# A change to a kernel

A Trainium2 kernel in Tile. Each change is traced through the code before it is run; then its result is given, and at the end why.

## The inputs

From the reference program:

~~~python
D_MODEL = 1024
BATCH = 1
SEQ = 256
DEPTH = 1
GRID_W = 64
CTX_LEN = 256
RET_HEADS = 8
RET_QK_DIM = 64
RET_V_DIM = 128
RET_QK_WIDTH = RET_HEADS * RET_QK_DIM
RET_V_WIDTH = RET_HEADS * RET_V_DIM
CHUNK = 128
ROPE_BASE = 10000.0
FOURIER_GROUPS = 4
FOURIER_GROUP_DIM = 128
FOURIER_WIDTH = FOURIER_GROUPS * FOURIER_GROUP_DIM
Q_OFF = 0
K_OFF = Q_OFF + RET_QK_WIDTH
V_OFF = K_OFF + RET_QK_WIDTH
G_OFF = V_OFF + RET_V_WIDTH
F_OFF = G_OFF + RET_V_WIDTH
IN_COLS = F_OFF + FOURIER_WIDTH
N_BRANCHES = 2
FFN_DIM = 2816
CONV_W = 3
N_MOD = 6
EPS = 1e-6
CHUNK_2 = 64
RMS_EPS = 1e-6
RW_HEADS = 8
RW_HEAD_DIM = 64
RW_WIDTH = RW_HEADS * RW_HEAD_DIM
RW_DECAY_LORA = 64
RW_AAA_LORA = 64
RW_GATE_LORA = 128
RW_GN_EPS = 64e-5
ML_HEADS = 4
ML_HEAD_DIM = 128
ML_WIDTH = ML_HEADS * ML_HEAD_DIM
ML_CONV = 4
ML_NORM_EPS = 1e-5
N_BRANCH = 2
PEER_HEADS = 8
PEER_KEYS = 128
PEER_EXPERTS = PEER_KEYS * PEER_KEYS
PEER_QDIM = 256
PEER_HALF = PEER_QDIM // 2
PEER_TOPK = 16
def setup_inputs(seed=0):
    out = dict(first_inputs(seed))
    for name, value in second_inputs(seed + 1).items():
        if name != "x":
            out[name + "_2"] = value
    return out
def setup_inputs(seed=0):
    import zlib
    import numpy as np
    out = dict(_drawn_inputs(seed))
    spreads = {}
    factors = {'b_mod': 2.731,
     'b_branch_gate': 36.556,
     'conv_b': 6.423,
     'norm1_g_2': 2.767,
     'rw_a0_2': 3.164,
     'rw_k_k_2': 64.0,
     'rw_k_a_2': 4.749,
     'rw_gn_w_2': 41.584,
     'rw_gn_b_2': 41.92,
     'ml_conv_q_b_2': 59.304,
     'ml_conv_k_b_2': 63.312,
     'ml_b_i_2': 64.0,
     'ml_norm_w_2': 39.84,
     'gate_b_2': 7.488,
     'norm2_g_2': 25.536,
     'final_g_2': 7.718}
    for name, (base, spread) in spreads.items():
        noise = np.random.default_rng([zlib.crc32(name.encode()), seed]).standard_normal(out[name].shape)
        drawn = base * np.exp(spread * noise) if base else spread * noise
        out[name] = __import__('jax').numpy.asarray(drawn.astype(out[name].dtype))
    for name, factor in factors.items():
        out[name] = (out[name] * factor).astype(out[name].dtype)
    return out
~~~

## The kernel

This version passes the check below. Parts that the changes do not touch are left out, as marked.

~~~python
import math
from contextlib import ExitStack
import numpy as np
import concourse.bass as bass
import concourse.tile as tile
from concourse import mybir
from concourse._compat import with_exitstack
F32 = mybir.dt.float32
F32R = mybir.dt.float32r
BF16 = mybir.dt.bfloat16
U32 = mybir.dt.uint32
AF = mybir.ActivationFunctionType
ALU = mybir.AluOpType
AX = mybir.AxisListType
PSUM = bass.MemoryType.PSUM
P = 128
T = 256
D = 1024
KT = D // P
NB = T // P
RH = 8
FFN = 2816
NUP = 11
TOPK = 16
PH = 8
START = "ssssmqmfmqmxnlnnn" + "f" + "hssss" + "c" + "qfqfqf"
NUPS = (11, 11, 11, 11)
BESIDE = (("v", 1), ("o", 1), ("q", 1), ("k", 1), ("g0", 2), ("g1", 2), ("g2", 1), ("g3", 1))
EPS = 1e-6
def _blob(parts):
    cols, off, arrs = {}, 0, []
    for name, a in parts:
        a = np.asarray(a, np.float32)
        full = np.zeros((P, int(np.prod(a.shape[1:]))), np.float32)
        full[: a.shape[0]] = a.reshape(a.shape[0], -1)
        cols[name] = (off, a.shape)
        off += full.shape[1]
        arrs.append(full)
    return np.ascontiguousarray(np.concatenate(arrs, axis=1)), cols
def _consts1():
    p = np.arange(P)
    t = np.arange(T)
    inv = (np.float32(10000.0) ** (-np.arange(16, dtype=np.float32) / np.float32(16))).astype(np.float32)
    row = (t // 64).astype(np.float32)
    col = (t % 64).astype(np.float32)
    ang = np.concatenate([row[:, None] * inv, col[:, None] * inv], axis=-1).astype(np.float32)
    cos = np.cos(ang).astype(np.float32).T[p % 32]
    sin = np.sin(ang).astype(np.float32).T[p % 32]
    rot = np.zeros((P, P), np.float32)
    for m in range(P):
        if m % 64 < 32:
            rot[m + 32, m] = -1.0
        else:
            rot[m - 32, m] = 1.0
    al = 2 * np.pi * np.outer(t, t) / T
# ... lines 56 to 59 left out
    _DFT = np.ascontiguousarray(np.concatenate([dl[:P], dl[P:], dd], axis=1).astype(np.float32))
    c = np.arange(384)[None, :] - 128 - p[:, None]
    return [
        ("rot", rot), ("cos", cos), ("sin", sin),
        ("toepa", np.maximum(c, 0)), ("toepb", np.maximum(-c, 0)),
        ("ip1", np.tile(t + 1, (P, 1))), ("rev", np.tile(T - t, (P, 1))),
    ]
def _consts2():
# ... lines 68 to 88 left out
    return [
# ... lines 90 to 94 left out
        ("reset", np.tile((t % 64 != 0), (P, 1))),
        ("causal", p[:, None] <= p[None, :]),
    ]
def _cols(v):
    return np.asarray(v).reshape(-1, P).T
# ... lines 100 to 112 left out
def _vec2(i):
    g = lambda n: i[n + "_2"][0]
    parts = [
        ("n1g", _cols(g("norm1_g"))), ("mu", _cols(g("rw_mu"))), ("w0", _cols(g("rw_w0"))),
        ("a0", _cols(g("rw_a0"))), ("kk", _cols(g("rw_k_k"))), ("ka", _cols(g("rw_k_a"))),
        ("rk", _cols(g("rw_r_k").reshape(-1))), ("gnw", _cols(g("rw_gn_w"))), ("gnb", _cols(g("rw_gn_b"))),
        ("cqw", np.stack([_cols(g("ml_conv_q_w")[j]) for j in range(4)], axis=1)), ("cqb", _cols(g("ml_conv_q_b"))),
        ("ckw", np.stack([_cols(g("ml_conv_k_w")[j]) for j in range(4)], axis=1)), ("ckb", _cols(g("ml_conv_k_b"))),
        ("mnw", _cols(g("ml_norm_w"))), ("gb", _cols(g("gate_b"))), ("n2g", _cols(g("norm2_g"))),
        ("bi", g("ml_b_i").reshape(4, 1)), ("bf", g("ml_b_f").reshape(4, 1)),
    ]
    return parts
def _chunks(w, width=512):
    k, n = w.shape
    return np.ascontiguousarray(w.reshape(k // P, P, n // width, width).transpose(2, 1, 0, 3))
def _layout(i):
# ... lines 129 to 132 left out
    io = np.ascontiguousarray(np.stack([np.eye(P), np.ones((P, P)), np.ones((P, P)), np.tile(np.arange(P), (P, 1))], axis=1).astype(np.float32))
# ... lines 134 to 158 left out
def pulls(work, n):
    def f():
        for _ in range(n):
            next(work, None)
    return f
class _Slots:
    def __init__(self, pool, classes):
        self.pool = pool
        self.classes = sorted(classes)
        self.free_ = {c: [f"s{c}_{i}" for i in range(n)] for c, n in classes}
        self.at = {}
    def __call__(self, shape, name, dt=F32):
        n = int(np.prod(shape[1:])) * 4
        c = next(c for c, _ in self.classes if c >= n)
        tag = self.free_[c].pop(0)
        t = self.pool.tile(shape, dt, tag=tag, name=name)
        self.at[name] = (c, tag)
        return t
    def free(self, *names):
        for n in names:
            c, tag = self.at.pop(n)
            self.free_[c].append(tag)
class _Builder:
    def __init__(self, tc, a, v1c, v2c, out, dbg):
        self.tc, self.nc, self.a, self.out, self.dbg = tc, tc.nc, a, out, dbg
        self.v1c, self.v2c = v1c, v2c
        self.busy = False
        self.ahead = []
    def dump(self, name, ap):
        if self.dbg is not None and name in self.dbg:
            self.nc.sync.dma_start(self.dbg[name], ap)
    def ps(self, name, dt=F32):
        return self.pp.tile([P, 512], dt, tag="b", name=name, bufs=4)
    def psd(self, name):
        return self.pp.tile([P, 512], F32, tag="d", name=name, bufs=4)
    def tmp(self, shape, name, dt=F32):
        n = int(np.prod(shape[1:]))
        tag, bufs = next(x[1:] for x in ((64, "t0", 8), (256, "t1", 6), (512, "t2", 4)) if x[0] >= n)
        return self.tp.tile(shape, dt, tag=tag, name=name, bufs=bufs)
    def split(self, src, h, l):
        self.nc.scalar.copy(h, src)
        self.nc.vector.tensor_sub(l, src, h.bitcast(F32))
    def weights(self, src, n=512, kts=2):
        nc = self.nc
        w = kts * n
        v = lambda t: t[:, :w].rearrange("p (k n) -> p k n", k=kts)
        wf = v(self.wp.tile([P, 1024], F32, tag="wf", name="wf", bufs=4))
        wh = v(self.wp.tile([P, 1024], F32R, tag="wh", name="wh", bufs=3))
        wl = v(self.wp.tile([P, 1024], F32R, tag="wl", name="wl", bufs=3))
        nc.sync.dma_start(wf, src)
        self.split(wf, wh, wl)
        return wh, wl
    def mm_b(self, ps, w, xs, k0, kts, c0, start, stop, n=P):
        nc, (xh, xl), (wh, wl) = self.nc, xs, w
        for k in range(kts):
            s, e = start and k == 0, stop and k == kts - 1
            p, q = wh[:, k, c0:c0 + n], wl[:, k, c0:c0 + n]
            nc.tensor.matmul(ps, p, xh[:, k0 + k, :], start=s, stop=False, skip_group_check=True)
            nc.tensor.matmul(ps, p, xl[:, k0 + k, :], start=False, stop=False, skip_group_check=True)
            nc.tensor.matmul(ps, q, xh[:, k0 + k, :], start=False, stop=e, skip_group_check=True)
    def mm_a(self, ps, w, xs, k0, kts, b, n, start, stop):
        nc, (xh, xl), (wh, wl) = self.nc, xs, w
        for k in range(kts):
            s, e = start and k == 0, stop and k == kts - 1
            x, y = xh[:, k0 + k, b * P:(b + 1) * P], xl[:, k0 + k, b * P:(b + 1) * P]
            nc.tensor.matmul(ps, x, wh[:, k, :n], start=s, stop=False)
            nc.tensor.matmul(ps, x, wl[:, k, :n], start=False, stop=False)
            nc.tensor.matmul(ps, y, wh[:, k, :n], start=False, stop=e)
    def lin(self, src, kts, n, bs=(), as_=(), beside=None):
        for _ in self.lin_units(src, kts, n, bs, as_, beside):
            pass
    def lin_units(self, src, kts, n, bs=(), as_=(), beside=None):
# ... lines 231 to 233 left out
        for k0 in range(0, kts, st):
# ... lines 235 to 241 left out
            for (x, _), pl in zip(as_, pa):
                for b in range(NB):
                    self.mm_a(pl[b][:, :n], w, x, k0, st, b, n, s, e)
            yield
        for (_, f), pl in zip(bs, pb):
            for i, ps in enumerate(pl):
                f(ps, 2 * i)
        for (_, f), pl in zip(as_, pa):
            for b, ps in enumerate(pl):
                f(ps[:, :n], b)
    def squares(self, xt, w=None, last=0, warm=False):
# ... lines 253 to 265 left out
    def rstd(self, xt, w=None, eps=None, sums=None):
        nc = self.nc
        if sums is None:
            sums = self.squares(xt, w, warm=w is not None)
        for _ in sums:
            pass
        ps = self.pss
        r = self.tmp([P, T], "rstd")
        nc.scalar.activation(r, ps[:, :T], AF.Sqrt, bias=self.eps if eps is None else eps, scale=1.0 / D)
        nc.vector.reciprocal(r, r)
        return r
    def norming(self, xt, r, mul, add, h, l):
        nc = self.nc
        for k in range(KT):
            t = self.tmp([P, T], "nt")
            nc.vector.scalar_tensor_tensor(t, xt[:, k], mul[:, k:k + 1], r, op0=ALU.mult, op1=ALU.mult)
            if add is None:
                self.split(t, h[:, k], l[:, k])
            else:
                s = add[:, k:k + 1]
                nc.scalar.activation(h[:, k], t, AF.Identity, bias=s)
                nc.vector.scalar_tensor_tensor(l[:, k], t, s, h[:, k].bitcast(F32), op0=ALU.add, op1=ALU.subtract)
            yield
    def normed(self, xt, r, mul, add):
        h, l = (self.hp.tile([P, KT, T], F32R, tag=i, name="hx" + i) for i in "hl")
        return (h, l), self.norming(xt, r, mul, add, h, l)
    def blob(self, src, cols, name, tag, width, queue=None):
        t = self.cp.tile([P, width], F32, tag=tag, name=name)
        (queue or self.nc.sync).dma_start(t[:, :src.shape[1]], src)
        def get(n):
            o, shp = cols[n]
            w = int(np.prod(shp[1:]))
            ap = t[:shp[0], o:o + w]
            if len(shp) == 3:
                ap = ap.rearrange("p (a b) -> p a b", a=shp[1])
            return ap
        return get
    def rope(self, dst, scale):
        nc = self.nc
        def consume(ps, n0):
            s = self.tmp([P, 2, T], "rs")
            nc.scalar.activation(s, ps, AF.Copy, scale=scale)
            pr = self.ps("psr").rearrange("p (a t) -> p a t", a=2)
            for i in range(2):
                nc.tensor.matmul(pr[:, i], self.C1("rot"), s[:, i], start=True, stop=True)
            u = self.tmp([P, 2, T], "ru")
            nc.vector.tensor_mul(u, pr, self.C1("sin")[:, None, :].to_broadcast([P, 2, T]))
            d = dst[:, n0:n0 + 2]
            nc.vector.tensor_mul(d, s, self.C1("cos")[:, None, :].to_broadcast([P, 2, T]))
            nc.vector.tensor_add(d, d, u)
        return consume
    def block1(self, xt):
        nc, tc, a, S = self.nc, self.tc, self.a, self.S
        V = self.V1
        xct = S([P, KT, T], "xct")
        ident, ones = self.ident, self.ones
        cp = self.cp
        cs = cp.tile([P, KT, 2], F32, name="cs")
        nc.scalar.activation(cs, V("cv"), AF.Silu)
        mod = cp.tile([P, 48], F32, name="mod")
        modc = cp.tile([P, 16], F32, name="modc")
        def mod_load(j, k0):
            wf = self.wp.tile([P, 1024], F32, tag="wf", name="wf", bufs=4).rearrange("p (k n) -> p k n", k=2)
            nc.sync.dma_start(wf, a["wmod"][j][:, k0:k0 + 2])
            return wf
        csh = cp.tile([P, KT, 2], F32R, name="csh")
        csl = cp.tile([P, KT, 2], F32R, name="csl")
# ... lines 333 to 377 left out
        m1 = cp.tile([P, 2, KT], F32, name="m1")
        def scales(j):
            js = slice(4 * j, 4 * j + 4)
            for i, m in enumerate((mod, modc)):
                nc.vector.scalar_tensor_tensor(m1[:, i, js], m[:, 8 + 4 * j:12 + 4 * j], 1.0, V("n1w")[:, js], op0=ALU.add, op1=ALU.mult)
# ... lines 383 to 385 left out
        lgp = cp.tile([P, 2, 4], F32, name="lgp")
        lgr = cp.tile([P, 2, 8], F32, name="lgr")
# ... lines 388 to 393 left out
        wctx = cp.tile([P, 2, 2, 8], F32, name="wctx")
# ... lines 395 to 398 left out
        self.fc = fc = cp.tile([P, KT], F32, name="fc")
# ... lines 400 to 408 left out
        hx, soon = self.normed(xt, r, m1[:, 0], mod[:, 0:8])
        qt = S([P, 4, T], "qt")
        f = S([P, 2, 512], "f")
        def fcopy(ps, b):
            nc.scalar.copy(f[:, b], ps)
# ... lines 414 to 433 left out
        def kctx(ps, b):
            ps = ps.rearrange("p (h d) -> p h d", h=8)
            for i in range(2):
                nc.vector.tensor_mul(kw[:, i, b].rearrange("p (h d) -> p h d", h=8), ps,
                                     wctx[:, i, b, :, None].to_broadcast([P, 8, 64]))
        units = iter(range(1000))
        def beside():
            n = next(units)
            if n < 12 or n % 2 == 0:
                next(rest, None)
# ... lines 444 to 448 left out
            def copy_to(dst, j=j):
                def f(ps, b):
                    nc.scalar.copy(dst[:, b, j * 512:(j + 1) * 512], ps)
                return f
# ... lines 453 to 467 left out
        stat = cp.tile([P, 2, RH, 2], F32, name="stat")
        o = S([P, 2, D], "o")
        for h in range(RH):
            rows = slice(64 * (h % 2), 64 * (h % 2) + 64)
            if h % 2 == 0:
                qd = self.tmp([P, 2, T], "qd")
                for i, n in enumerate(("ip1", "rev")):
                    nc.scalar.activation(qd[:, i], C(n), AF.Exp, scale=lgp[:, i, h // 2:h // 2 + 1])
                    nc.vector.tensor_mul(qd[:, i], qd[:, i], qt[:, h // 2])
# ... lines 477 to 479 left out
            nc.scalar.activation(e, e, AF.Exp)
            nc.vector.tensor_add(e[:, 128:256], e[:, 128:256], ident)
            ps = self.ps("pssc").rearrange("p (a t) -> p a t", a=2)
            pt = self.tmp([P, 2, T], "pt")
# ... lines 484 to 493 left out
            for b in range(2):
                bs = self.tmp([P, 6], "bs")
                nc.vector.bn_stats(bs, po[:, b * P:(b + 1) * P])
                nc.vector.bn_aggr(stat[:, b, h], bs)
            nc.scalar.copy(o[:, :, h * P:(h + 1) * P], po[:, :256].rearrange("p (b e) -> p b e", b=2))
        self.dump("o", o)
        gs = S([P, 2, D], "gs")
        for j in range(2):
            def silu(ps, b, j=j):
                nc.scalar.activation(gs[:, b, j * 512:(j + 1) * 512], ps, AF.Silu)
            self.lin(a["win"][4 + j], KT, 512, as_=[(hx, silu)], beside=beside)
        gr = S([P, KT, T], "gr")
        gf = S([P, KT, T], "gf")
        for j in range(4):
            def gates(ps, n0, j=j):
                for i in range(2):
                    n = 4 * j + n0 + i
                    nc.scalar.activation((gr if n < 8 else gf)[:, n % 8], ps[:, i], AF.Sigmoid, bias=V("bbg")[:, n:n + 1])
            self.lin(a["wbg"][j], KT, 512, bs=[(hx, gates)], beside=beside)
        foh = S([P, 4, T], "foh", F32R)
        fol = S([P, 4, T], "fol", F32R)
# ... lines 515 to 518 left out
        for g in range(4):
# ... lines 520 to 526 left out
            pz = self.ps("psz")
            for i, (w, x) in enumerate(((0, s[:, 0, :129]), (0, s[:, 1, :127]), (1, s[:, 0, 129:]), (2, s[:, 1, 127:254]))):
                o0, o1 = ((0, 129), (129, 256), (1, 128), (129, 256))[i]
                nc.tensor.matmul(pz[:, o0:o1], dd[:, w], x, start=i == 0, stop=i > 1, skip_group_check=True)
            self.split(pz[:, :T], foh[:, g], fol[:, g])
        S.free("f")
        S.free("v", "kt", "qt", "st")
        rs = cp.tile([P, 2, RH], F32, name="rs8")
        nc.scalar.activation(rs, stat[:, :, :, 1], AF.Sqrt, bias=self.eps)
        nc.vector.reciprocal(rs, rs)
        for b in range(2):
            for h in range(RH):
                hs = slice(h * P, (h + 1) * P)
                nc.vector.tensor_scalar(o[:, b, hs], o[:, b, hs], stat[:, b, h, 0:1], rs[:, b, h:h + 1],
                                        op0=ALU.subtract, op1=ALU.mult)
            nc.vector.tensor_mul(o[:, b], o[:, b], gs[:, b])
        roh, rol = (self.hp.tile([P, KT, T], F32R, tag=i, name="ro" + i) for i in "hl")
        for b in range(2):
            for q in range(2):
                pt = self.ps("pstr").rearrange("p (a t) -> p a t", a=4)
                for i in range(4):
                    nc.tensor.transpose(pt[:, i], o[:, b, (4 * q + i) * P:(4 * q + i + 1) * P], ident)
                self.split(pt, roh[:, 4 * q:4 * q + 4, b * P:(b + 1) * P], rol[:, 4 * q:4 * q + 4, b * P:(b + 1) * P])
        S.free("gs", "o")
        mh, ml = self.merge(beside, gr, gf, (a["wro"], KT, (roh, rol)), (a["wfo"], 4, (foh, fol)))
        S.free("foh", "fol", "gr", "gf")
        sums = self.squares(xt, last=3, warm=True)
        def half():
            yield beside()
            yield beside()
            for _ in range(2):
                for _ in range(2):
                    next(sums)
                yield beside()
        half = pulls(half(), 1)
        for j in range(2):
            def yout(ps, n0, j=j):
                for i in range(2):
                    n = 4 * j + n0 + i
                    nc.vector.scalar_tensor_tensor(xt[:, n], ps[:, i], mod[:, 16 + n:17 + n], xt[:, n], op0=ALU.mult, op1=ALU.add)
            self.lin(a["wo"][j], KT, 512, bs=[((mh, ml), yout)], beside=half if j else beside)
        S.free("mh", "ml")
        self.dump("x1", xt)
        for _ in rest:
            pass
        m2 = cp.tile([P, KT], F32, name="m2")
        nc.vector.scalar_tensor_tensor(m2, mod[:, 32:40], 1.0, V("n2w"), op0=ALU.add, op1=ALU.mult)
        r = self.rstd(xt, sums=sums)
        h2, soon = self.normed(xt, r, m2, mod[:, 24:32])
        cw, cb = V("cw"), V("cb")
        acc = [self.ps("acc").rearrange("p (a t) -> p a t", a=2) for _ in range(4)]
        def down(j, fh, fl):
            for k in range(2):
                w = self.weights(a["wdn"][j][:, k:k + 1], D, 1)
                for n in range(8):
                    self.mm_b(acc[n // 2][:, n % 2], w, (fh[:, k:k + 1], fl[:, k:k + 1]), 0, 1, n * P,
                              j == 0 and k == 0 and n % 2 == 0, j == NUP - 1 and k == 1)
            S.free("fh%d" % j, "fl%d" % j)
        late = []
        for j in range(NUP):
            act = {}
            def conv(ps, n0, j=j):
                cv = self.tmp([P, 2, T], "cv")
                for i in range(2):
                    n = (0 if n0 == 0 else 22) + 2 * j + i
                    nc.scalar.activation(cv[:, i], ps[:, i], AF.Identity, bias=cb[:, n:n + 1], scale=cw[:, 1, n:n + 1])
                    nc.vector.scalar_tensor_tensor(cv[:, i, 1:], ps[:, i, :T - 1], cw[:, 0, n:n + 1], cv[:, i, 1:], op0=ALU.mult, op1=ALU.add)
                    nc.vector.scalar_tensor_tensor(cv[:, i, :T - 1], ps[:, i, 1:], cw[:, 2, n:n + 1], cv[:, i, :T - 1], op0=ALU.mult, op1=ALU.add)
                act[n0] = cv
            self.lin(a["wup"][j], KT, 512, bs=[(h2, conv)], beside=None if j else pulls(soon, 2))
            nc.scalar.activation(act[0], act[0], AF.Gelu_apprx_tanh)
            nc.vector.tensor_mul(act[0], act[0], act[2])
# ... lines 599 to 611 left out
        nc, S = self.nc, self.S
        for j in range(2):
            def first(ps, n0, j=j):
                n = 4 * j + n0
                nc.vector.tensor_mul(gf[:, n:n + 2], ps, gf[:, n:n + 2])
# ... lines 617 to 621 left out
            def second(ps, n0, j=j):
                n = 4 * j + n0
                nc.vector.tensor_mul(gr[:, n:n + 2], ps, gr[:, n:n + 2])
                nc.vector.tensor_add(gr[:, n:n + 2], gr[:, n:n + 2], gf[:, n:n + 2])
                self.split(gr[:, n:n + 2], mh[:, n:n + 2], ml[:, n:n + 2])
            self.lin(one[0][j], one[1], 512, bs=[(x, second)], beside=beside)
        return mh, ml
    def block2(self, xt, C, V):
        nc, tc, a, S = self.nc, self.tc, self.a, self.S
        gp, f = self.cp, self.V1("fnw")
        fn = gp.tile([P, KT], F32, name="fn")
        nc.vector.tensor_mul(fn, f, V("n1g"))
        hx, soon = self.normed(xt, self.rstd(xt, self.fc, self.eps2), fn, None)
        r = self.rstd(xt)
        pre = {}
        def early():
            for n in ("mq", "mk", "og"):
                pre[n] = S([P, 4, T], n)
            for n in ("gr", "gf"):
                pre[n] = S([P, KT, T], n)
        self.early, self.pre, self.yr = early, pre, None
        chain = self.chain(hx, soon, xt, r, C, V)
        next(chain)
        va = self.va = self.cp.tile([P, 2, 4, P + 1], F32, name="va")
        nc.vector.memset(va[:, :, :, P:], 1.0)
        gr, gf = pre["gr"], pre["gf"]
        def vcopy(ps, b):
            nc.scalar.copy(va[:, b, :, :P], ps.rearrange("p (h d) -> p h d", h=4))
        def osig(ps, n0):
            nc.scalar.activation(pre["og"][:, n0:n0 + 2], ps, AF.Sigmoid)
        def gates(j):
            def f(ps, n0):
                for i in range(2):
                    n = 4 * j + n0 + i
                    nc.scalar.activation((gr if n < 8 else gf)[:, n % 8], ps[:, i], AF.Sigmoid, bias=V("gb")[:, n:n + 1])
            return f
        lins = {
            "q": (a["wml"][0], [(hx, self.ml_conv(pre["mq"], "cqw", "cqb", None, V))], []),
            "k": (a["wml"][1], [(hx, self.ml_conv(pre["mk"], "ckw", "ckb", P ** -0.5, V))], []),
            "v": (a["wml"][2], [], [(hx, vcopy)]),
            "o": (a["wml"][3], [(hx, osig)], []),
        }
        for j in range(4):
            lins["g%d" % j] = (a["wg2"][j], [(hx, gates(j))], [])
        def mixing(which):
            for n, m in which:
                w, bs, as_ = lins[n]
                self.lin(w, KT, 512, bs=bs, as_=as_, beside=pulls(chain, m))
        mixing(BESIDE[:6])
        while self.yr is None:
            next(chain)
        def last():
            mixing(BESIDE[6:])
            for _ in chain:
                pass
            return self.ym
        mh, ml = self.merge(pulls(chain, 1), gf, gr, (a["pml"], 4, last), (a["prw"], 4, self.yr))
        S.free("yrh", "yrl", "ymh", "yml", "gr", "gf")
        sums = self.squares(xt, last=3, warm=True)
        half = iter([None] * 2 + [sums] * 2)
        def squares():
            s = next(half)
            if s is not None:
                next(s)
                next(s)
        for j in range(2):
            def yout(ps, n0, j=j):
                n = 4 * j + n0
                nc.vector.tensor_add(xt[:, n:n + 2], ps, xt[:, n:n + 2])
            self.lin(a["wo2"][j], KT, 512, bs=[((mh, ml), yout)], beside=squares if j else None)
        self.sums = sums
        S.free("mh", "ml")
        self.dump("x4", xt)
    def chain(self, hx, soon, xt, r, C, V):
        yield from self.rwkv(hx, soon, xt, r, C, V)
        yield from self.mlstm(C, V)
    def rwkv(self, hx, soon, xt, r, C, V):
        nc, tc, a, S = self.nc, self.tc, self.a, self.S
        ident, rp = self.ident, self.cp
        omu = rp.tile([P, 14], F32, name="omu")
        nc.vector.tensor_scalar(omu, V("mu"), -1.0, 1.0, op0=ALU.mult, op1=ALU.add)
        def shift(dst, m0):
            def consume(ps, n0):
                for i in range(2):
                    d, m = dst[:, n0 + i], m0 + n0 + i
                    nc.scalar.activation(d, ps[:, i], AF.Copy, scale=omu[:, m:m + 1])
                    nc.vector.scalar_tensor_tensor(d[:, 1:], ps[:, i, :T - 1], V("mu")[:, m:m + 1], d[:, 1:], op0=ALU.mult, op1=ALU.add)
            return consume
        zl = self.tmp([P, 2, T], "zl")
        self.lin(a["wlo"][0], KT, 256, bs=[(hx, shift(zl, 12))], beside=pulls(soon, 4))
        self.early()
        zk = S([P, 4, T], "zk")
        self.lin(a["wrw"][1], KT, 512, bs=[(hx, shift(zk, 4))])
        for k in range(KT):
            nc.vector.scalar_tensor_tensor(xt[:, k], xt[:, k], self.V1("fnw")[:, k:k + 1], r, op0=ALU.mult, op1=ALU.mult)
        self.dump("x3", xt)
        zr = S([P, 4, T], "zr")
        zv = S([P, 4, T], "zv")
        z = {}
        first = self.rwkv_first(zl, zk, z, C, V)
        self.lin(a["wrw"][0], KT, 512, bs=[(hx, shift(zr, 0))], beside=pulls(first, 1))
        self.lin(a["wrw"][2], KT, 512, bs=[(hx, shift(zv, 8))], beside=pulls(first, 1))
        for _ in first:
            pass
        lw, at, gt, kk, nr = (z[n] for n in ("lw", "at", "gt", "kk", "nr"))
        self.ml_gates(hx, C, V)
        yield
        kr = S([P, 4, 2, 2, P], "kr")
        bt = S([P, 4, T], "bt")
        bon = S([P, 4, T], "bon")
        oka = rp.tile([P, 4], F32, name="oka")
        nc.vector.tensor_scalar(oka, V("ka"), -1.0, 1.0, op0=ALU.mult, op1=ALU.add)
        pend = rp.tile([P, 4, 4], F32, name="pend")
        sp = lambda x: x.rearrange("p (b t) -> p b t", b=2)
        for n in range(4):
# ... lines 737 to 760 left out
            nc.vector.tensor_mul(zk[:, n], zk[:, n], cl)
            yield
        S.free("lw", "at", "kkn", "zr")
        rm = C("rwmask").rearrange("p a t -> p (a t)")
        zs = [self.cp.tile([P, 4, 64], F32, name="zs%d" % i) for i in range(4)]
        nc.vector.memset(zs[0], 0.0)
        yt = S([P, 4, T], "yt")
        for b in range(2):
            bs = slice(b * P, (b + 1) * P)
            tm = {}
            for name, src in (("b", bt), ("k", zk), ("v", zv), ("q", None)):
                d = S([P, 4, P], "tm" + name)
                ps = self.ps("pstm").rearrange("p (a t) -> p a t", a=4)
                for n in range(4):
                    nc.tensor.transpose(ps[:, n], kr[:, n, b, 0] if src is None else src[:, n, bs], ident)
                nc.scalar.copy(d, ps)
                tm[name] = d.rearrange("p n d -> p (n d)")
            yield
            mts = [S([P, 4, 4, P], "mt%d" % i) for i in range(2)]
            mt = lambda h, i: mts[h // 4][:, h % 4, i]
            rt = S([P, RH, P], "rt")
            tt = S([P, RH, P], "tt")
            for h in range(RH):
# ... lines 784 to 790 left out
                if h % 4 == 3:
                    yield
            def turn():
                for g in range(2):
                    ps = self.ps("pstt").rearrange("p (a t) -> p a t", a=4)
                    for y in range(4):
                        nc.tensor.transpose(ps[:, y], rt[:, 4 * g + y], ident)
                    nc.scalar.copy(tt[:, 4 * g:4 * g + 4], ps)
            idb = ident[:, None, :].to_broadcast([P, 4, P])
            for g in range(2):
                ys = slice(4 * g, 4 * g + 4)
                nc.vector.tensor_mul(rt[:, ys], mts[g][:, :, 0], C("lev1t")[:, None, :].to_broadcast([P, 4, P]))
                nc.vector.tensor_sub(rt[:, ys], idb, rt[:, ys])
            turn()
            yield
            for lv in range(1, 6):
                for g in range(2):
# ... lines 808 to 817 left out
                if lv < 5:
                    turn()
                yield
            ktt = S([P, 4, P], "ktt")
            u = S([P, 512], "u")
# ... lines 823 to 835 left out
            nc.scalar.activation(uv, pu, AF.Copy, scale=-1.0)
            yield
            for half in range(2):
                ch = 2 * b + half
# ... lines 840 to 850 left out
                if ch < 3:
# ... lines 852 to 859 left out
                    nc.vector.tensor_mul(z, z, pend[:, :, ch:ch + 1].to_broadcast([P, 4, 64]))
                yield
            ps = self.ps("psy").rearrange("p (n t) -> p n t", n=4)
            for h in range(RH):
# ... lines 864 to 871 left out
            nc.scalar.copy(yt[:, :, bs], ps)
            S.free("tmb", "tmk", "tmv", "tmq", "mt0", "mt1", "rt", "tt", "ktt", "u", "uv")
        S.free("kr", "bt", "zk", "zv")
        yrh = S([P, 4, T], "yrh", F32R)
        yrl = S([P, 4, T], "yrl", F32R)
        for n in range(4):
# ... lines 878 to 892 left out
            self.split(y, yrh[:, n], yrl[:, n])
            yield
        self.dump("yrw", yt)
        S.free("yt", "bon", "grw")
        self.yr = yrh, yrl
    def rwkv_first(self, zl, zk, z, C, V):
        nc, a, S = self.nc, self.a, self.S
        lora = self.wp.tile([P, 1024], F32, tag="wf", name="lora", bufs=4)
# ... lines 901 to 906 left out
        for n in range(4):
# ... lines 908 to 917 left out
            if n % 2:
                yield
        kk = S([P, 4, T], "kkn")
        pn = self.ps("psn")
        for n in range(4):
# ... lines 923 to 925 left out
            nc.tensor.matmul(pn[:8, :T], C("hs")[:, n], sq, start=n == 0, stop=n == 3)
        yield
        nr = self.cp.tile([8, T], F32, name="nr")
        nc.scalar.activation(nr, pn[:8, :T], AF.Sqrt)
        nc.vector.tensor_scalar(nr, nr, 1e-12, None, op0=ALU.max)
        nc.vector.reciprocal(nr, nr)
        z.update(lw=lw, at=at, gt=gt, kk=kk, nr=nr)
        yield
    def ml_gates(self, hx, C, V):
        nc, a = self.nc, self.a
        ident, mp = self.ident, self.cp
        ps = self.ps("psi")
        self.mm_b(ps[:8, :T], self.weights(a["wif"][0], 8, KT), hx, 0, KT, 0, True, True, 8)
        zi = self.tmp([8, T], "zi")
        nc.scalar.copy(zi, ps[:8, :T])
# ... lines 941 to 953 left out
        rho = mp.tile([4, T], F32, name="rho")
# ... lines 955 to 957 left out
        gc = mp.tile([P, 2, 2, 4], F32, name="gc")
        ps = self.ps("psgc").rearrange("p (a c) -> p a c", c=4)
        for i, s in enumerate((gr, mm)):
            for b in range(2):
                nc.tensor.transpose(ps[:, 2 * i + b, :], s[:, b * P:(b + 1) * P], ident[:4, :4])
        nc.vector.tensor_copy(gc.rearrange("p a b c -> p (a b) c"), ps[:, :4])
        nc.scalar.activation(gc[:, 1], gc[:, 1], AF.Exp, scale=-1.0)
        self.rho, self.gc = rho, gc
    def ml_conv(self, dst, w, bias, scale, V):
        nc = self.nc
        def consume(ps, n0):
            for i in range(2):
                n = n0 + i
                d = dst[:, n]
                nc.scalar.activation(d, ps[:, i], AF.Identity, bias=V(bias)[:, n:n + 1], scale=V(w)[:, 3, n:n + 1])
                for j in range(3):
                    o = 3 - j
                    nc.vector.scalar_tensor_tensor(d[:, o:], ps[:, i, :T - o], V(w)[:, j, n:n + 1], d[:, o:], op0=ALU.mult, op1=ALU.add)
            d = dst[:, n0:n0 + 2]
            nc.scalar.activation(d, d, AF.Silu)
            if scale is not None:
                nc.vector.tensor_scalar(d, d, scale, None, op0=ALU.mult)
        return consume
    def mlstm(self, C, V):
        nc, tc, a, S = self.nc, self.tc, self.a, self.S
        ident, mp = self.ident, self.cp
        qt, kt, og, va, rho, gc = self.pre["mq"], self.pre["mk"], self.pre["og"], self.va, self.rho, self.gc
        num = S([P, 2, 4, P], "num")
        ymh = S([P, 4, T], "ymh", F32R)
        yml = S([P, 4, T], "yml", F32R)
        den = mp.tile([P, 2, 4], F32, name="den")
        vr = mp.tile([P, 2, 4], F32, name="vr")
        stat = mp.tile([P, 2, 4, 2], F32, name="mstat")
        for h in range(4):
            pr = self.ps("psrho")
            nc.tensor.matmul(pr[:, :T], C("sel4")[:, h], rho, start=True, stop=True)
            pts = []
            for s in range(2):
                t0 = s * P
                n = T - t0
                e = self.tmp([P, T], "me")
                nc.vector.tensor_scalar(e[:, :n], pr[:, t0:T], gc[:, 0, s, h:h + 1], 0.0, op0=ALU.subtract, op1=ALU.max)
                nc.scalar.activation(e[:, :n], e[:, :n], AF.Exp, scale=-1.0)
                nc.vector.tensor_mul(e[:, :P], e[:, :P], C("causal"))
                ps = self.ps("psms")
                nc.tensor.matmul(ps[:, :n], kt[:, h, t0:t0 + P], qt[:, h, t0:], start=True, stop=True)
                pt = self.tmp([P, T], "mpt")
                nc.vector.tensor_mul(pt[:, :n], ps[:, :n], e[:, :n])
                pts.append(pt)
            for b in range(2):
                po = self.ps("psmo")
                for s in range(b + 1):
                    nc.tensor.matmul(po[:, :P + 1], pts[s][:, (b - s) * P:(b - s) * P + P], va[:, s, h, :], start=s == 0, stop=s == b)
                nc.scalar.activation(den[:, b, h:h + 1], po[:, P:P + 1], AF.Abs)
                bs = self.tmp([P, 6], "mbs")
                nc.vector.bn_stats(bs, po[:, :P])
                nc.vector.bn_aggr(stat[:, b, h], bs)
                nc.scalar.copy(num[:, b, h], po[:, :P])
            yield
            if h % 2 == 0:
                continue
            hs = slice(h - 1, h + 1)
            d, r = den[:, :, hs], vr[:, :, hs]
            nc.vector.tensor_max(d, d, gc[:, 1, :, hs])
            nc.vector.reciprocal(d, d)
            nc.vector.tensor_mul(r, stat[:, :, hs, 1], d)
            nc.vector.tensor_mul(r, r, d)
            nc.scalar.activation(r, r, AF.Sqrt, bias=self.eps_ml)
            nc.vector.reciprocal(r, r)
            nc.vector.tensor_mul(r, r, d)
            for g in (h - 1, h):
                for b in range(2):
                    nc.vector.tensor_scalar(num[:, b, g], num[:, b, g], stat[:, b, g, 0:1], vr[:, b, g:g + 1], op0=ALU.subtract, op1=ALU.mult)
                ps = self.ps("pstm2")
                for b in range(2):
                    nc.tensor.transpose(ps[:, b * P:(b + 1) * P], num[:, b, g], ident)
                nc.vector.scalar_tensor_tensor(og[:, g], ps[:, :T], V("mnw")[:, g:g + 1], og[:, g], op0=ALU.mult, op1=ALU.mult)
                self.split(og[:, g], ymh[:, g], yml[:, g])
            yield
        S.free("mq", "mk", "num")
        self.dump("yml", og)
        S.free("og")
        self.ym = ymh, yml
    def residual(self, xt):
        nc = self.nc
        self.acc = [[self.ps("acc") for _ in range(2)] for _ in range(NB)]
        for b in range(NB):
            for k in range(KT):
                nc.tensor.matmul(self.acc[b][k // 4][:, k % 4 * P:(k % 4 + 1) * P], xt[:, k, b * P:(b + 1) * P], self.ident,
                                 start=k % 4 == 0, stop=False, skip_group_check=True)
    def k2(self, shape, name, dt=F32):
        return self.kp.tile(shape, dt, tag="k", name=name, bufs=6)
    def ksm(self, shape, name, dt=F32):
        return self.kp.tile(shape, dt, tag="m", name=name, bufs=8)
    def topk(self, s, b, j):
        nc = self.nc
        neg = -3.0e38
        def best(v, i, x):
            nc.vector.max(v[:, 0:8], x)
            nc.vector.max_index(i[:, 0:8], v[:, 0:8], x)
            nc.vector.match_replace(x, v[:, 0:8], x, neg)
            nc.vector.max(v[:, 8:16], x)
            nc.vector.max_index(i[:, 8:16], v[:, 8:16], x)
        sv = self.ksm([P, 4, TOPK], "sv")
        si = self.ksm([P, 4, TOPK], "si", U32)
        for i in range(4):
            best(sv[:, i], si[:, i], s[:, i])
            if i % 2:
                yield
        sf = self.ksm([P, 4, TOPK], "sf")
        nc.vector.tensor_copy(sf, si)
# ... lines 1069 to 1071 left out
        for h in range(2):
            nc.vector.tensor_add(cd[:, h], sv[:, 2 * h, :, None].to_broadcast([P, TOPK, TOPK]),
                                 sv[:, 2 * h + 1, None, :].to_broadcast([P, TOPK, TOPK]))
            best(bv[:, h], bp[:, h], cd[:, h].rearrange("p a b -> p (a b)"))
            yield
        pos = self.ksm([P, 2, 2, TOPK], "pos", U32)
        nc.vector.tensor_scalar(pos[:, 0], bp, 4, None, op0=ALU.logical_shift_right)
# ... lines 1079 to 1081 left out
        for w in range(2):
# ... lines 1083 to 1087 left out
            nc.vector.tensor_reduce(self.pick[b][:, w, 2 * j:2 * j + 2], oh, axis=AX.X, op=ALU.add)
            yield
        mx = self.ksm([P, 2], "mx")
        nc.vector.tensor_copy(mx, bv[:, :, 0])
# ... lines 1092 to 1096 left out
        nc.vector.tensor_mul(self.pick[b][:, 2, 2 * j:2 * j + 2], bv, sm[:, :, None].to_broadcast([P, 2, TOPK]))
        yield
    def experts(self, th, tl):
        nc, a, kp = self.nc, self.a, self.kp
        ident, iota = self.ident, self.iota
        W = self.bp.tile([P, P, T], F32, name="W")
        self.pick = [kp.tile([P, 3, PH, TOPK], F32, tag="pick", name="pick%d" % b, bufs=3) for b in range(NB)]
# ... lines 1104 to 1107 left out
        def settle(keep=0):
            while len(late) > keep:
                late.pop(0)()
        def put(ps):
            n, t0 = self.n, 4 * self.m
            if t0 < T:
                nc.scalar.activation(W[:, n:n + 2, t0:], ps[:, :, t0:], AF.Gelu)
            if t0:
                g = self.k2([P, 2, T], "g")[:, :, :t0]
                nc.scalar.activation(g, ps[:, :, :t0], AF.Gelu)
                nc.vector.tensor_mul(W[:, n:n + 2, :t0], W[:, n:n + 2, :t0], g)
            self.n += 2
# ... lines 1120 to 1132 left out
        def onehot(m):
            p = pt[4 * m // P]
            ts = slice(4 * m % P, 4 * m % P + 4)
            q1 = self.k2([P, 4, P], "q1")
            q2 = self.k2([P, 4, P], "q2")
            for i in range(4):
                t = 4 * m % P + i
                nc.vector.tensor_scalar(q1[:, i], iota, p[:, 0, t:t + 1], p[:, 2, t:t + 1], op0=ALU.is_equal, op1=ALU.mult)
            nc.vector.tensor_tensor(q2, iota[:, None, :].to_broadcast([P, 4, P]), p[:, 1, ts, None].to_broadcast([P, 4, P]), op=ALU.is_equal)
            return q1, q2
# ... lines 1143 to 1146 left out
            def put():
                n, t0 = self.n, 4 * self.m
                v = W[:, :, t0:t0 + 4].rearrange("p i t -> p t i")
                if n:
                    nc.vector.tensor_mul(v[:, :, :n], ps[:, :, :n], v[:, :, :n])
                if n < P:
                    nc.scalar.copy(v[:, :, n:], ps[:, :, n:])
                self.m += 1
            return put
        todo = []
        def beside():
            while todo:
                if next(todo[0], 0) is None:
                    return
                todo.pop(0)
        for j in range(4):
            def cq(ps, n0):
                nc.scalar.copy(q[n0 // 2], ps)
# ... lines 1165 to 1169 left out
            sk = self.wp.tile([P, 1024], F32, tag="wf", name="sk", bufs=4)[:, :512].rearrange("p (a t) -> p a t", a=4)
# ... lines 1171 to 1183 left out
        for b in range(NB):
            ps = self.psd("pspt").rearrange("p (a t) -> p a t", a=4)
            for i in range(3):
                nc.tensor.transpose(ps[:, i], self.pick[b][:, i].rearrange("p h k -> p (h k)"), ident)
            pt.append(kp.tile([P, 3, P], F32, tag="pick", name="pickt%d" % b, bufs=3))
            nc.scalar.copy(pt[b], ps[:, :3])
        G = T // 4
# ... lines 1191 to 1195 left out
            def step(m=m):
                nonlocal q
                r, q = q, onehot(m + 1) if m + 1 < G else None
                settle()
                late.append(gates(*r))
# ... lines 1201 to 1206 left out
        def out(n, b, w, wv):
            (wh, wl), (vh, vl) = w, wv
            x, y = (z[:, n % 2, b * P:(b + 1) * P] for z in (wh, wl))
            for c in range(2):
                cs = slice(c * 512, (c + 1) * 512)
                nc.tensor.matmul(acc[b][c], x, vh[:, 0, cs], start=False, stop=False, skip_group_check=True)
                nc.tensor.matmul(acc[b][c], x, vl[:, 0, cs], start=False, stop=False, skip_group_check=True)
                nc.tensor.matmul(acc[b][c], y, vh[:, 0, cs], start=False, stop=n == P - 1, skip_group_check=True)
# ... lines 1215 to 1224 left out
        fg = self.wp.tile([P, 1024], F32, tag="wf", name="fg", bufs=4)
        nc.sync.dma_start(fg, a["fg"].to_broadcast([P, D]))
        for b in range(NB):
# ... lines 1228 to 1245 left out
            nc.vector.scalar_tensor_tensor(o[1], acc[b][1], r, f[1], op0=ALU.mult, op1=ALU.mult)
            for c, q in enumerate((nc.scalar if b else nc.sync, nc.sync)):
                q.dma_start(self.out[0, b * P:(b + 1) * P, c * 512:(c + 1) * 512], o[c])
@with_exitstack
def tile_blocks(ctx, tc, a, v1c, v2c, out, dbg=None):
    nc = tc.nc
    k = _Builder(tc, a, v1c, v2c, out, dbg)
    gp = k.gp = ctx.enter_context(tc.tile_pool(name="g", bufs=1))
    k.hp = ctx.enter_context(tc.tile_pool(name="h", bufs=1))
    k.wp = ctx.enter_context(tc.tile_pool(name="wp", bufs=1))
    k.pp = ctx.enter_context(tc.tile_pool(name="pp", bufs=1, space=PSUM))
    for n, v in (("eps", EPS), ("eps_gn", 64e-5), ("eps_ml", 1e-5), ("eps2", EPS * EPS)):
        t = gp.tile([P, 1], F32, name=n)
        nc.vector.memset(t, v)
        setattr(k, n, t)
    io = gp.tile([P, 4, P], F32, name="io")
    k.consts = lambda: nc.sync.dma_start(io, a["io"])
    k.ident, k.ones, k.onesrow = io[:, 0], io[:, 1], io[:, 1:3].rearrange("p a t -> p (a t)")
    k.iota = io[:, 3]
    k.warm = gp.tile([P, 1], F32, name="warm")
    with ExitStack() as c0:
        k.cp = c0.enter_context(tc.tile_pool(name="cb", bufs=1))
        k.S = _Slots(c0.enter_context(tc.tile_pool(name="s", bufs=1)), [(2048, 7), (4096, 12), (8192, 6)])
        k.tp = c0.enter_context(tc.tile_pool(name="t", bufs=1))
# ... lines 1270 to 1272 left out
        xt = k.S([P, KT, T], "xt")
        k.block1(xt)
        C = V = k.blob(a["cv2"], v2c, "cv2", "blob", wid, nc.gpsimd)
# ... lines 1276 to 1282 left out
    with ExitStack() as c1:
        k.bp = c1.enter_context(tc.tile_pool(name="w", bufs=1))
        k.kp = c1.enter_context(tc.tile_pool(name="k", bufs=1))
        k.experts(th, tl)
def kernel(**inputs):
    import concourse.bacc as _bacc
    from concourse.bass_utils import run_bass_kernel_spmd as _run
    nc = _bacc.Bacc("TRN2", target_bir_lowering=False, num_devices=1)
    arrays, v1c, v2c = _layout(inputs)
    aps = {n: nc.dram_tensor(f"in_{n}_dram", v.shape, mybir.dt.from_np(v.dtype), kind="ExternalInput").ap()
           for n, v in arrays.items()}
    out = nc.dram_tensor("out_0_dram", (1, T, D), F32, kind="ExternalOutput").ap()
    with tile.TileContext(nc) as tc:
        tile_blocks(tc, aps, v1c, v2c, out)
    r = _run(nc, [{f"in_{n}_dram": v for n, v in arrays.items()}], core_ids=[0])
    return r.results[0]["out_0_dram"]
~~~

## The check

Each version is built for the chip and then run in the instruction-level simulator with its race detector on. The run must end, and the outputs must be finite and agree with the reference within bounds. A version can fail by a data race, a semaphore race, a deadlock, NaN or inf, wrong values, a read of memory that it has not written, or a refusal by the build. The simulator fills memory that was never written with NaN and refuses most reads of bytes that still belong to an earlier tile. Tile gives a tile its slot at its first write; tiles of one tag take their slots in the order in which the code first writes them, while other ready work may be reordered; a deadlock over slots is found when the kernel is built.

## Change 1, to the kernel above

~~~diff
--- before.py
+++ after.py
@@ -25,7 +25,7 @@
 PH = 8
 START = "ssssmqmfmqmxnlnnn" + "f" + "hssss" + "c" + "qfqfqf"
 NUPS = (11, 11, 11, 11)
-BESIDE = (("v", 1), ("o", 1), ("q", 1), ("k", 1), ("g0", 2), ("g1", 2), ("g2", 1), ("g3", 1))
+BESIDE = (("v", 1), ("q", 1), ("k", 1), ("g0", 2), ("g1", 2), ("o", 2), ("g2", 1), ("g3", 1))
 EPS = 1e-6
 def _blob(parts):
     cols, off, arrs = {}, 0, []
~~~

### Trace

1. The diff has one hunk.
   - `BESIDE` is reordered: "o" moves from second place to sixth, and its number goes from 1 to 2.
   - It touches the `og` tile (a 4096-byte slot), the emission order of the `q`, `k`, `g0`, `g1` and `o` products, their PSUM accumulators and "wf"/"wh"/"wl" weights, and how far `chain` runs under each.

2. `mixing(BESIDE[:6])` formerly covered v, o, q, k, g0, g1. It now covers v, q, k, g0, g1, o. The set is the same, and `last` still does g2 and g3, so no product is dropped. Every dictionary key exists and shapes do not change.

3. Units per product. `lin_units` loops `for k0 in range(0, kts, st)`, and the lines that set `st` and call `beside` are left out. The printed callers pin the count. `weights` holds `kts=2` of 512 columns in 1024 elements, so KT=8 gives 4 units. The first up-projection uses `pulls(soon, 2)` against the 8 yields of `norming`, which is 4 calls. `half = iter([None] * 2 + [sums] * 2)` also holds exactly 4 entries. So each product calls `beside` 4 times.

4. Where the consumer sits: `f(ps, 2 * i)` comes after the whole k0 loop. `osig`, the only writer of `pre["og"]`, is therefore emitted after all the pulls of its own product.

5. Pulls during the first six.
   - Before: 4+4+4+4+8+8 = 32.
   - After: v 1-4, q 5-8, k 9-12, g0 13-20, g1 21-28, o 29-36. The last unit of o makes pulls 35 and 36.

6. Yields of `rwkv` after the one `next(chain)` consumes.
   - The n loop gives 4.
   - Each b gives 1 (tm), 2 (h%4==3), 1 (turn), 5 (lv), 1 (uv) and 2 (half), which is 12, so 24 for both.
   - The last n loop gives 4. The printed total is 32.
   - Some lines inside these loops are left out, so this counts printed yields only. The old 32 pulls match it exactly.

7. Pull 33 therefore resumes after the last rwkv yield, sets `self.yr`, enters `mlstm`, and runs h=0 to its `yield`. Pull 34 runs h=1 to its first `yield`. Is anything missing there? `kt` and `qt` are written at the ends of q and k (after pulls 8 and 12), `va` after pull 4, and `rho` and `gc` in `ml_gates`. All are in place.

8. Pull 35 continues h=1 past `if h % 2 == 0`. With g=0 it emits `nc.vector.scalar_tensor_tensor(og[:, g], ps[:, :T], V("mnw")[:, g:g + 1], og[:, g], ...)`. Has `og` been written? `early` only calls `S(...)`, which writes nothing. `osig` comes after pull 36 by steps 4 and 5. The vector instruction's in1 is thus `og[:, 0]`, with no earlier write to that tile in the code. g=1 repeats it.

9. Could dependency tracking defer the read until `osig`? The read precedes the write in code order, so the tracker sees a later overwrite (WAR/WAW) and keeps `osig` behind it. No line closes this question. The bytes are unwritten or an earlier tile's leavings. `self.split(og[:, g], ymh[:, g], yml[:, g])` then passes them on before `osig` runs.

10. Did the old order avoid it? `osig` was emitted after pull 8, and `while self.yr is None: next(chain)` made pull 33. The first `og` read came during g2, well after the write.

11. Slots of the 4096 class. Early `num`, `ymh` and `yml` join mq, mk, og, yrh and yrl, making 8 of 12. The final yields free `mq`, `mk` and `num` only past pull 36. `_Slots` does not run dry, and this suspicion closes.

12. PSUM. `mlstm` now takes "b" tiles (psrho, psms, psmo, pstm2) under o. It took the same tiles under g2 and g3, where the lin accumulators are likewise open. In mlstm's code order at most psrho and one score tile are live together, and every psmo is read out by its Abs activation, its `bn_stats` and its copy. The accumulator tags are in the left-out lines. The Trainium skill's PSUM page puts 8 banks in a partition, and "b" and "d" use 4 each, unchanged.

13. The tail. If 36 pulls are spent, `chain` stands after h=2's yield, and `yr` is set. g2 and g3 offer 8 more pulls, and `pulls` uses `next(work, None)`, so exhaustion is harmless. `self.ym` is set before `last` returns.

14. Weighing. The one fault is step 8: pull 35 reads `og` ahead of its only writer, in emission order and so on every schedule. It rests on the yield count, where left-out lines could hide extra yields, but the old numbers match the printed count. The forecast is a read of memory never written or still another tile's. NaN or wrong values would be later effects.

Verdict before the run: it reads memory that it has not written, or goes out of bounds (chance of passing: 10 in 100).

### Result

The version read memory that it had not written, or went out of bounds.

~~~text
RuntimeError: Attempt to read data for sbuf tensor og_5484 (id: 713) accessed memory that's uninitialized
~~~

## Trying a fix

Step 8 found it: the message's `og_5484` is the `og` tile that pull 35 reads before `osig` writes it. The chain needs to hold that read until `osig` has run; waiting inside `mlstm` keeps both the new place and the 2 of "o".

~~~diff
--- before.py
+++ after.py
@@ -650,4 +650,5 @@
         def osig(ps, n0):
             nc.scalar.activation(pre["og"][:, n0:n0 + 2], ps, AF.Sigmoid)
+            pre["osig"] = n0 == 2
         def gates(j):
             def f(ps, n0):
@@ -1026,4 +1027,6 @@
             nc.vector.reciprocal(r, r)
             nc.vector.tensor_mul(r, r, d)
+            while not self.pre.get("osig"):
+                yield
             for g in (h - 1, h):
                 for b in range(2):
~~~

Pulls 35 and 36 now stop at the wait, so both halves of `og` are written in code order before `scalar_tensor_tensor` reads them. No PSUM tile or rotating temporary is used across that yield. The drain in `last` comes after `osig`, so it cannot spin. The remaining risk is `mlstm` taking "b" tiles while the accumulators of "o" are open; the left-out allocation could matter, but similar products already carry such pulls. Chance of passing: 91 in 100.

The patched version passed the check.

The run confirms that the wait leaves no reported fault under "o"; the patched version was not run on a chip. The patch cures the fault: `osig` is now emitted before `og` is read, with the place and number of "o" kept. By the printed counts, it gives up the `og` work of pull 35 and all the work of pull 36. By the same counts, giving "o" 1, or placing it before "g1", would be another mend; neither was run.

## Why change 1 failed

The deciding rule comes from the code's emission order and the message: a read emitted before its writer gets no dependency on it. `early` only reserves the tile's name and writes nothing.

Before the change, "o" took pulls 5 to 8, so `osig` had filled `og` before `mlstm` began.

A chip would be harmed, by the code: leftover bytes would stand in for the sigmoid gate, and the split into `ymh` and `yml` would carry them into the merge. Not run on a chip.

The trace in hindsight. Step 8 decided it, on the counts of steps 5 to 7. These recount: g0 ends at pull 20, g1 at 28 and "o" spans 29 to 36; the yields are 4 + 2 × 12 + 4 = 32. Step 11's eight slots also recount.

Step 4 calls `osig` "the only writer" of `pre["og"]`. `mlstm` writes `og[:, g]` too, but in the same instruction that reads it, so `osig` remains the only writer that could fill it first.

Step 10 places the first `og` read during g2, which the printed code does not support: `merge` is itself given `pulls(chain, 1)`, and the lines that decide whether its product on `self.yr` pulls before `last` runs are left out. Step 12's "under g2 and g3" has the same gap. Step 10's conclusion stands, because in the old order `osig` is emitted after pull 8 in either case.

Step 3's four units, step 6's total and step 12's accumulator tags rest partly on left-out lines. The failing run settles step 9's doubt about a deferred read; neither run proves the exact pull number. The failing version was built and reached the simulator, and the patched version passed with `mlstm` work still allowed under "o", which agrees with the closures of steps 11 and 12.

To carry over. When products that interleave with a generator are reordered or given more pulls, count the generator's yields against the pulls. Check that each tile that a product's consumer fills and the generator reads is filled, in emission order, before the pull that reads it, or that the generator waits for it; the consumer comes only after its own product's pulls.
